# A change to a kernel

A Trainium2 kernel in raw Bass for eight cores. Each change is traced through the code before it is run; then its result is given, and at the end why.

## The inputs

From the reference program:

~~~python
D_MODEL = 2048
BATCH = 4
SEQ = 2048
DEPTH = 2
POOL_WIDTH = D_MODEL // 2
POOL_GROUPS = 4
POOL_GROUP_DIM = POOL_WIDTH // POOL_GROUPS
POOL_WINDOWS = (2, 4, 8, 16)
RWKV_WIDTH = D_MODEL // 2
RWKV_HEAD_DIM = 64
RWKV_HEADS = RWKV_WIDTH // RWKV_HEAD_DIM
DECAY_LORA = 64
AAA_LORA = 64
MV_LORA = 32
RMS_EPS = 1e-6
LNX_EPS = 64e-5
N_SHIFT_COLS = 4 * RWKV_WIDTH + DECAY_LORA + AAA_LORA
N_IN = 2 * POOL_WIDTH + N_SHIFT_COLS + 2 * D_MODEL
def setup_inputs(seed: int = 0) -> dict:
    key = jax.random.key(seed)
    ks = jax.random.split(key, 32)
    f32 = jnp.float32
    nrm = lambda k, shape, s: jax.random.normal(k, shape, f32) * s
    L, Lm = DEPTH, DEPTH - 1
    H, N = RWKV_HEADS, RWKV_HEAD_DIM
    return {
        "x": nrm(ks[0], (BATCH, SEQ, D_MODEL), 1.0),
        "c": nrm(ks[1], (BATCH, D_MODEL), 1.0),
        "w_ada": nrm(ks[2], (L, D_MODEL, 3 * D_MODEL), D_MODEL ** -0.5),
        "b_ada": nrm(ks[3], (L, 3 * D_MODEL), 0.02),
        "g_pre": 1.0 + nrm(ks[4], (L, D_MODEL), 0.05),
        "w_in": nrm(ks[5], (L, D_MODEL, N_IN), D_MODEL ** -0.5),
        "w_pool": nrm(ks[6], (L, POOL_GROUPS, POOL_GROUP_DIM, POOL_GROUP_DIM), POOL_GROUP_DIM ** -0.5),
        "pool_scale": jax.random.uniform(ks[7], (L, POOL_WIDTH), f32, 0.5, 1.5),
        "mu_shift": jax.random.uniform(ks[8], (L, N_SHIFT_COLS), f32, 0.0, 1.0),
        "w_decay_up": nrm(ks[9], (L, DECAY_LORA, RWKV_WIDTH), DECAY_LORA ** -0.5),
        "w0": jax.random.uniform(ks[10], (L, RWKV_WIDTH), f32, -3.0, 1.0),
        "w_aaa_up": nrm(ks[11], (L, AAA_LORA, RWKV_WIDTH), AAA_LORA ** -0.5),
        "a0": nrm(ks[12], (L, RWKV_WIDTH), 0.5),
        "w_mv_down": nrm(ks[13], (Lm, D_MODEL, MV_LORA), D_MODEL ** -0.5),
        "mu_mv": jax.random.uniform(ks[14], (Lm, MV_LORA), f32, 0.0, 1.0),
        "w_mv_up": nrm(ks[15], (Lm, MV_LORA, RWKV_WIDTH), MV_LORA ** -0.5),
        "mv0": nrm(ks[16], (Lm, RWKV_WIDTH), 0.5),
        "k_k": 0.85 + nrm(ks[17], (L, RWKV_WIDTH), 0.05),
        "k_a": 1.0 + nrm(ks[18], (L, RWKV_WIDTH), 0.05),
        "r_k": nrm(ks[19], (L, H, N), 0.1),
        "lnx_g": 1.0 + nrm(ks[20], (L, RWKV_WIDTH), 0.05),
        "lnx_b": nrm(ks[21], (L, RWKV_WIDTH), 0.02),
        "w_br_a": nrm(ks[22], (L, POOL_WIDTH, D_MODEL), POOL_WIDTH ** -0.5),
        "w_br_b": nrm(ks[23], (L, RWKV_WIDTH, D_MODEL), RWKV_WIDTH ** -0.5),
        "w_out": nrm(ks[24], (L, D_MODEL, D_MODEL), D_MODEL ** -0.5),
        "g_post": 1.0 + nrm(ks[25], (L, D_MODEL), 0.05),
    }
~~~

## The kernel

This version passes the check below. Parts that the changes do not touch are left out, as marked.

~~~python
import numpy as np
import concourse.bass as bass
import concourse.mybir as mybir
from concourse.bass_utils import run_bass_kernel_spmd
F32 = mybir.dt.float32
BF16 = mybir.dt.bfloat16
AF = mybir.ActivationFunctionType
ALU = mybir.AluOpType
ENGS = ("pe", "act", "dve", "pool", "sp")
EPOCH = 30000
D = 2048
NT = 2048
NKT = 16
HF = 1024
NIN = 10368
NPROJ = 6272
C0 = float(np.exp(-0.5))
RMS_EPS = 1e-6
LNX_EPS = 64e-5
W = 512
NPR = 8
U0, ZA0, R0, K0, V0, Z0, LO0, GA0 = 0, 1024, 2048, 3072, 4096, 5120, 6144, 6272
CG_PRE, CPSC, CMU, CMU_LO, CMU_MV = 0, 16, 24, 56, 57
CW0, CA0, CMV0, CKK, CKA, CRK, CLG, CLB = 58, 66, 74, 82, 90, 98, 106, 114
CG_POST, CB_ADA = 122, 138
NCOLS = 186
DOMU, DOMU_LO, DOMU_MV = 0, 32, 33
DHW, DHA, DHMV, DKA2, DOKA, DHKK, DNKK, DHPS = 34, 42, 50, 58, 66, 74, 82, 90
NDC = 98
MAGIC = 1597463007.0
class Prog:
# ... lines 32 to 44 left out
    def _sem(self, key):
        if key not in self.sems:
            cm = self.nc.semaphore("s_%s_%s" % (key[0], key[1]))
            h = cm.__enter__()
            self._stack.append(cm)
            self.sems[key] = h
        return self.sems[key]
    def _note(self, waits):
        for (k_, v) in waits:
            if k_ in self.waited:
                self.waited[k_].add(v)
# ... lines 56 to 70 left out
        need = {}
# ... lines 72 to 92 left out
    def _finish(self, tok, eng, reads, writes):
        c = dict(self.seen[eng])
        k, v = tok
        c[k] = v
        self.vc[tok] = c
        for r in reads:
            self.readers.setdefault(r, []).append(tok)
        for w in writes:
            self.last_w[w] = tok
            self.readers[w] = []
# ... lines 103 to 117 left out
    def dma(self, eng, out, in_, semname, reads=(), writes=()):
        if self._defer is not None:
            self._defer.append(("dma", eng, (out, in_, semname), tuple(reads), tuple(writes), (14.0 if semname == "l_dA" else 8.0) if eng == "pool" else 4.0))
            return None
        key = ("dma", semname)
        waits = self._deps(eng, reads, writes, skipkey=key)
        self.dma_cnt[key] = self.dma_cnt.get(key, 0) + 16
        tok = (key, self.dma_cnt[key])
        def fn(e, out=out, in_=in_):
            return e.dma_start(out=out, in_=in_)
        self.q[eng].append((waits, fn, key, 16))
        self._finish(tok, eng, reads, writes)
        return tok
    def ctl(self, kind, arg):
        self._defer.append((kind, arg))
    def merge_streams(self, lists, banks=(), hop=0.12, look=0.1):
        eng_free = {e: 0.0 for e in ENGS}
        kw, kr = {}, {}
# ... lines 136 to 139 left out
        def psk(x):
            return x[:2] in ("pb", "pT")
        def keys(rec):
            rd, wr = [], []
            for r in rec[3]:
                r = r.key if isinstance(r, Hold) else r
                (wr if psk(r) else rd).append(r)
            for w_ in rec[4]:
                wr.append(w_.key if isinstance(w_, Hold) else w_)
            return rd, wr
# ... lines 150 to 227 left out
        return max(eng_free.values())
    def barrier(self, skip=()):
        toks = []
        for e in ENGS:
            if self.cnt[e] > 0:
                toks.append((e, self.cnt[e]))
        for key, val in self.dma_cnt.items():
            if any(key[1].startswith(x) for x in skip):
                continue
            toks.append((key, val))
        for e in ENGS:
            waits = []
            for (k_, v) in toks:
                if e == "pe" and k_ == "pe":
                    continue
                if self.seen[e].get(k_, 0) >= v:
                    continue
                waits.append((k_, v))
                self.seen[e][k_] = v
            if waits:
                self._note(waits)
                self.q[e].append((waits, None, None, 0))
# ... lines 250 to 253 left out
        def semval(k_, v):
            if k_ in rank:
                r = rank[k_][v]
                return self._sem((k_, (r - 1) // EPOCH)), (r - 1) % EPOCH + 1
            return self._sem(k_), v
# ... lines 259 to 276 left out
            def _(e):
                run(e, prog.q["pe"])
            @block.scalar
            def _(e):
                run(e, prog.q["act"])
            @block.vector
            def _(e):
                run(e, prog.q["dve"])
            @block.gpsimd
            def _(e):
                run(e, prog.q["pool"])
            @block.sync
            def _(e):
                run(e, prog.q["sp"])
I32 = mybir.dt.int32
class Hold:
    def __init__(self):
        self.bank = None
    def bind(self, bank):
        self.bank = bank
        self.key = bank[0]
        self.ap = bank[1]
    def v(self, n, fn=None):
        return Lz(self, fn or (lambda a: a[:, 0:n]), n)
class Lz:
    def __init__(self, hold, fn, n):
        self.hold = hold
        self.fn = fn
        self.n = n
def rv(x):
    return x.fn(x.hold.ap) if isinstance(x, Lz) else x
class Arena:
    def __init__(self, ap):
        self.ap = ap
        self.cap = ap.shape[1]
        self.off = 0
    def reset(self, off=0):
        self.off = off
    def take(self, shape, dt):
        n = 1
        for d_ in shape[1:]:
            n *= d_
        units = n * (1 if dt == BF16 else 2)
        units = (units + 15) // 16 * 16
        assert self.off + units <= self.cap, ("arena overflow", self.off, units, self.cap)
        v = self.ap[0:shape[0], self.off:self.off + units]
        self.off += units
        if dt != BF16:
            v = v.bitcast(dt)
        v = v[:, 0:n]
        if len(shape) == 3:
            v = v.rearrange("p (a b) -> p a b", b=shape[2])
        if len(shape) == 4:
            v = v.rearrange("p (a b c) -> p a b c", b=shape[2], c=shape[3])
        return v
class K:
    def __init__(self, nc):
        self.nc = nc
        self.P = Prog(nc)
    def sb(self, name, shape, dt):
        return self.nc.alloc_sbuf_tensor(name, list(shape), dt).ap()
    @staticmethod
    def _n(ap):
        if isinstance(ap, Lz):
            return ap.n
        n = 1
        for d_ in ap.shape[1:]:
            n *= d_
        return n
    def _cd(self, out, eng="dve", mult=1.0):
        n = self._n(out)
        if eng == "act":
            return 0.2 + n / 1200.0
        return 0.165 + n / 960.0 * mult
    def mm(self, out, lhsT, rhs, start, stop, r, w, skip=False):
        self.P.op("pe", lambda e: e.matmul(rv(out), lhsT, rhs, start=start, stop=stop, skip_group_check=skip), r, w,
                  cost=max(64.0, self._n(out)) / 2400.0 * (0.5 if lhsT.shape[0] <= 64 and lhsT.shape[1] <= 64 else 1.0),
                  cls=(lhsT.shape[0] + 63) // 64 * 2 + (lhsT.shape[1] + 63) // 64)
    def tr(self, out, in_, ident, r, w):
        self.P.op("pe", lambda e: e.transpose(rv(out), in_, ident), r, w, cost=0.06, cls=6)
    def act(self, out, in_, func, r, w, bias=None, scale=1.0, accum=None):
        def fn(e):
            kw = {}
            if bias is not None:
                kw["bias"] = bias
            if accum is not None:
                kw["accum_out"] = accum
            return e.activation(out=rv(out), in_=rv(in_), func=func, scale=scale, **kw)
        self.P.op("act", fn, r, w, cost=self._cd(out, "act") + (0.08 if not isinstance(scale, float) else 0.0))
    def tt(self, out, a, b, op, r, w, eng="dve", fast=1.0):
        self.P.op(eng, lambda e: e.tensor_tensor(out=rv(out), in0=rv(a), in1=rv(b), op=op), r, w,
                  cost=self._cd(out, eng, fast))
    def ts1(self, out, a, s, op, r, w, eng="dve", fast=1.0):
        self.P.op(eng, lambda e: e.tensor_single_scalar(out=rv(out), in_=rv(a), scalar=s, op=op), r, w,
                  cost=self._cd(out, eng, fast))
    def ts2(self, out, a, s1, s2, op0, op1, r, w, eng="dve", fast=1.0):
        self.P.op(eng, lambda e: e.tensor_scalar(out=rv(out), in0=rv(a), scalar1=s1, scalar2=s2, op0=op0, op1=op1), r, w,
                  cost=self._cd(out, eng, fast))
    def stt(self, out, a, s, b, op0, op1, r, w, eng="dve"):
        self.P.op(eng, lambda e: e.scalar_tensor_tensor(out=rv(out), in0=rv(a), scalar=s, in1=rv(b), op0=op0, op1=op1),
                  r, w, cost=self._cd(out, eng) + (0.06 if not isinstance(s, float) else 0.0))
    def cp(self, out, in_, r, w, eng="dve", fast=1.0, scale=1.0):
        if eng == "act":
            self.act(out, in_, AF.Copy, r, w, scale=scale)
        else:
            self.P.op(eng, lambda e: e.tensor_copy(out=rv(out), in_=rv(in_)), r, w, cost=self._cd(out, eng, fast))
    def recip(self, out, in_, r, w):
        self.P.op("dve", lambda e: e.reciprocal(out=rv(out), in_=rv(in_)), r, w, cost=self._cd(out, "dve", 6.0))
    def memset(self, ap, val, w, eng="dve"):
        self.P.op(eng, lambda e: e.memset(ap, val), (), w, cost=self._cd(ap, eng, 0.5))
    def scan(self, out, d0, d1, r, w):
        self.P.op("dve", lambda e: e.tensor_tensor_scan(out=out, data0=d0, data1=d1, initial=0.0,
                                                        op0=ALU.mult, op1=ALU.add), r, w, cost=self._cd(out, "dve", 2.0))
    def asel(self, out, in_, pattern, cmp_op, fill, cm, r, w):
        self.P.op("pool", lambda e: e.affine_select(out=out, in_=in_, pattern=pattern, compare_op=cmp_op,
                                                     fill=fill, base=0, channel_multiplier=cm), r, w)
    def dma(self, eng, out, in_, sem, r=(), w=()):
        self.P.dma(eng, out, in_, sem, r, w)
    def newton(self, v, ti, nb, key):
        self.ts1(ti, v.bitcast(I32), 1, ALU.logical_shift_right, [key], [key])
        self.ts2(ti, ti, -1.0, MAGIC, ALU.mult, ALU.add, [key], [key])
        y = ti.bitcast(F32)
        for _ in range(3):
            self.tt(nb, v, y, ALU.mult, [key], [key])
            self.stt(nb, nb, -0.5, y, ALU.mult, ALU.mult, [key], [key])
            self.stt(y, nb, 1.5, y, ALU.add, ALU.mult, [key], [key])
        return y
SCANK = set(("ar", "Wt", "bon", "z2", "DT", "OW", "Hall", "rtp", "bt", "kt", "vb", "kt_tok", "bt_tok", "v_tok", "mRB", "mRK", "mP",
             "mAK", "XAx", "XAa", "ZAz", "ZAa", "f_y", "bxB", "yo0", "yo1", "Hn", "HOW", "vt", "hlB", "n2", "hlE", "cy_k", "cy_v",
             "cy_r", "cy_z", "tmp0", "tmp1", "f_k", "f_v", "f_r", "sg", "S", "tha", "kmod", "Wi", "bxE0", "bxE1", "vfb", "th2"))
STOP = None
NSI = 4 * NPR
ONLY = None
class StopBuild(Exception):
    pass
def build_program():
    nc = bass.Bass("TRN2", target_bir_lowering=False)
    k = K(nc)
    P = k.P
    def din(name, shape, dt=F32):
        return nc.dram_tensor(name, list(shape), dt, kind="ExternalInput").ap()
    x_in = din("x", [NT, D])
    cT_in = din("cT", [128, NKT])
    w_ada = din("w_ada", [2, D, 3 * D])
    w_in = din("w_in", [2, D, NIN])
    w_pool = din("w_pool", [2, 4, 256, 256])
# ... lines 423 to 428 left out
    w_out = din("w_out", [2, D, D])
    cols_in = din("cols", [2, 128, NCOLS])
    msk_in = din("msk", [128, 1])
    cnt2_in = din("cnt2", [128, 16])
    y_out = nc.dram_tensor("y", [HF, D], F32, kind="ExternalOutput").ap()
    sgT = nc.dram_tensor("sgT", [2 * D, NT], BF16, kind="Internal").ap()
    yabT = nc.dram_tensor("yabT", [D, NT], BF16, kind="Internal").ap()
    vfT = nc.dram_tensor("vfT", [1024, NT], F32, kind="Internal").ap()
    xmid = nc.dram_tensor("xmid", [NT, D], F32, kind="Internal").ap()
    ggd = nc.dram_tensor("ggd", [2, 16, 128], F32, kind="Internal").ap()
    cols = [k.sb("cols%d" % l, [128, NCOLS], F32) for l in range(2)]
    dcs = [k.sb("dcs%d" % l, [128, NDC], F32) for l in range(2)]
    modc = [k.sb("modc%d" % l, [128, 48], F32) for l in range(2)]
    gsc = k.sb("gsc", [128, 16], F32)
    cT = k.sb("cTs", [128, NKT], F32)
    thc = k.sb("thc", [128, NKT], F32)
    condT = k.sb("condT", [128, NKT], BF16)
    ident = k.sb("ident", [128, 128], BF16)
    identf = k.sb("identf", [128, 128], F32)
# ... lines 448 to 457 left out
    one16 = k.sb("one16", [128, 16], F32)
    cnt2 = k.sb("cnt2s", [128, 16], F32)
    invc = k.sb("invc", [128, 8, 16], F32)
    msk = k.sb("msks", [128, 1], F32)
    ssq = k.sb("ssq", [128, 64], F32)
    nv = k.sb("nv", [128, 3], F32)
    big = k.sb("big", [128, 102912], BF16)
    TCAP = 102912
    HSZ = 32768
    A = Arena(big)
    pb = [nc.alloc_psum_tensor("pb%d" % i, [128, 512], F32).ap() for i in range(3)]
    pF = nc.alloc_psum_tensor("pF", [128, 1024], F32).ap()
    FA, FB = pF[:, 0:512], pF[:, 512:1024]
    FC = nc.alloc_psum_tensor("pFC", [128, 512], F32).ap()
    BU = nc.alloc_psum_tensor("pBU", [128, 512], F32).ap()
    BY = nc.alloc_psum_tensor("pBY", [128, 512], F32).ap()
    POOLB = [("pb%d" % i, pb[i]) for i in range(3)] + [("pbY", BY)]
    mtmp = A.take([128, 128], F32)
    k.memset(identf, 0.0, ["identf"])
    k.asel(identf, identf, [[-1, 128]], ALU.not_equal, 1.0, 1, ["identf"], ["identf"])
    k.cp(ident, identf, ["identf"], ["ident"])
    for h in range(2):
        hs = slice(h * 64, h * 64 + 64)
        k.cp(idx64[hs, :], identf[hs, hs], ["identf"], ["idx64"])
    for (m, mk_, cmpop, cm, coef) in ((m_su, "m_su", ALU.is_gt, -1, 1), (m_u, "m_u", ALU.is_ge, -1, 1),
                                      (m_sl, "m_sl", ALU.is_gt, 1, -1)):
        k.memset(mtmp, 1.0, ["mtmp"])
        k.asel(mtmp, mtmp, [[coef, 128]], cmpop, 0.0, cm, ["mtmp"], ["mtmp"])
        for h in range(2):
            hs = slice(h * 64, h * 64 + 64)
            k.cp(m[hs, :], mtmp[hs, hs], ["mtmp"], [mk_])
    for (t_, v_, kk) in ((bd1, 1.0, "bd1"), (bdm, -1.0 / 64, "bdm")):
        k.memset(t_, 0.0, [kk])
        k.memset(t_[0:64, 0:64], v_, [kk])
        k.memset(t_[64:128, 64:128], v_, [kk])
    for (t_, v_, kk) in ((sel1, 1.0, "sel1"), (selm, 1.0 / 64, "selm")):
        k.memset(t_, 0.0, [kk])
        k.memset(t_[0:64, 0:1], v_, [kk])
        k.memset(t_[64:128, 1:2], v_, [kk])
    k.memset(smask, 1.0, ["smask"])
    k.memset(smask.rearrange("p (c j) -> p c j", j=64)[:, :, 0:1], 0.0, ["smask"])
    k.memset(ssq, 0.0, ["ssq"])
    k.memset(one16, 1.0, ["one16"])
    k.scan(cnt16, one16, one16, ["one16"], ["cnt16"])
    k.dma("sp", cT, cT_in, "l_c", w=["cT"])
    k.dma("sp", msk, msk_in, "l_msk", w=["msk"])
    k.dma("sp", cnt2, cnt2_in, "l_cnt2", w=["cnt2"])
    for l in range(2):
        k.dma("sp", cols[l], cols_in[l], "l_cols%d" % l, w=["cols%d" % l])
    for g in range(4):
        for i, (c_, ck_) in enumerate(((cnt16, "cnt16"), (cnt2, "cnt2"))):
            k.ts1(invc[:, i * 4 + g, :], c_, float(2 ** (g + 1)), ALU.min, [ck_], ["invc"])
    k.recip(invc, invc, ["invc"], ["invc"])
    k.act(thc, cT, AF.Tanh, ["cT"], ["thc"], scale=0.5)
    k.stt(thc, thc, 1.0, cT, ALU.add, ALU.mult, ["thc", "cT"], ["thc"])
    k.ts1(condT, thc, 0.5, ALU.mult, ["thc"], ["condT"])
    for l in range(2):
        ck, dk = "cols%d" % l, "dcs%d" % l
        k.ts2(dcs[l][:, DOMU:DOMU + 34], cols[l][:, CMU:CMU + 34], -1.0, 1.0, ALU.mult, ALU.add, [ck], [dk])
        k.ts1(dcs[l][:, DHW:DHW + 24], cols[l][:, CW0:CW0 + 24], 0.5, ALU.mult, [ck], [dk])
        k.ts1(dcs[l][:, DKA2:DKA2 + 8], cols[l][:, CKA:CKA + 8], 0.5, ALU.mult, [ck], [dk])
        k.ts2(dcs[l][:, DOKA:DOKA + 8], cols[l][:, CKA:CKA + 8], -0.5, 1.0, ALU.mult, ALU.add, [ck], [dk])
        k.ts1(dcs[l][:, DHKK:DHKK + 8], cols[l][:, CKK:CKK + 8], 0.5, ALU.mult, [ck], [dk])
        k.ts1(dcs[l][:, DNKK:DNKK + 8], cols[l][:, CKK:CKK + 8], -1.0, ALU.mult, [ck], [dk])
        k.ts1(dcs[l][:, DHPS:DHPS + 8], cols[l][:, CPSC:CPSC + 8], 0.5, ALU.mult, [ck], [dk])
    P.barrier()
    def col(l, c):
        return cols[l][:, c:c + 1]
    def dc(l, c):
        return dcs[l][:, c:c + 1]
    def stage_end(tag):
        if STOP == tag:
            P.barrier()
            raise StopBuild()
    def load_cols(dst, src, c0, wd, sem, key):
        v = src.rearrange("(kt p) n -> p kt n", p=128)
        for q4 in range(4):
            k.dma("pool", dst[:, q4 * 4:(q4 + 1) * 4, 0:wd], v[:, q4 * 4:(q4 + 1) * 4, c0:c0 + wd], sem, w=[key])
    def s1_norm(tt_, xs, xk, junk, xnb, xnk):
        k.act(junk, xs, AF.Square, [xk], ["junk", "ssq%d" % (tt_ % 2)], accum=ssq[:, tt_:tt_ + 1])
        nk = "nv"
        k.ts2(nv[:, 0:1], ssq[:, tt_:tt_ + 1], 1.0 / D, RMS_EPS, ALU.mult, ALU.add, ["ssq%d" % (tt_ % 2)], [nk])
        y = k.newton(nv[:, 0:1], nv[:, 1:2].bitcast(I32), nv[:, 2:3], nk)
        k.ts1(xnb, xs, y, ALU.mult, [xk, nk], [xnk], fast=0.5)
    def s1_tr(tt_, xnb, xnk, hT, banks):
        for hf in range(2):
            pk, pt = banks[hf]
            ptb = pt.bitcast(BF16).rearrange("p (f t) -> p f t", t=128)
            for j in range(8):
                ft = hf * 8 + j
                k.tr(ptb[:, j, :], xnb[:, ft * 128:(ft + 1) * 128], ident, [xnk, "ident"], [pk])
            k.cp(hT[:, hf * 8:hf * 8 + 8, tt_ * 128:(tt_ + 1) * 128], ptb[:, 0:8, :], [pk],
                 ["hT%d" % (tt_ // 4)], eng=("act" if hf else "dve"))
    def s1_mod(l, hT, tb):
        for ft in range(NKT):
            v = hT[:, ft, tb * 512:(tb + 1) * 512]
            if ft % 3 == 2:
                k.act(v, v, AF.Identity, ["hT%d" % tb, "gsc", "modc%d" % l], ["hTm%d_%d" % (tb, ft)],
                      bias=modc[l][:, ft:ft + 1], scale=gsc[:, ft:ft + 1])
            else:
                k.ts2(v, v, gsc[:, ft:ft + 1], modc[l][:, ft:ft + 1], ALU.mult, ALU.add,
                      ["hT%d" % tb, "gsc", "modc%d" % l], ["hTm%d_%d" % (tb, ft)], fast=0.5)
    def mk_gsc(l):
        k.stt(gsc, modc[l][:, 16:32], 1.0, cols[l][:, CG_PRE:CG_PRE + 16], ALU.add, ALU.mult,
              ["modc%d" % l, "cols%d" % l], ["gsc"])
    def streams(*fns):
        out = []
        for f in fns:
            P._defer = []
            f()
            out.append(P._defer)
            P._defer = None
        return out
    def phase0(hT, pre):
        A.reset(HSZ)
        NCH = 4
        wch = [A.take([128, 4096], BF16) for _ in range(NCH)]
        xt = [A.take([128, D], F32) for _ in range(3)]
        xnb = [A.take([128, D], BF16) for _ in range(2)]
        junk = A.take([128, D], BF16)
        assert A.off <= TCAP - 7680
        def ldc(kt):
            s_ = kt % NCH
            for hf in range(2):
                k.dma("pool", wch[s_][:, hf * 2048:(hf + 1) * 2048],
                      w_ada[0][kt * 128:(kt + 1) * 128, hf * 2048:(hf + 1) * 2048], "l_wch%d" % s_, w=["wch%d" % s_])
        def adamm():
            for kt in range(NCH):
                ldc(kt)
            for kt in range(NKT):
                s_ = kt % NCH
                for c in range(32):
                    k.mm(BU[:, c:c + 1], wch[s_][:, c * 128:(c + 1) * 128], condT[:, kt:kt + 1], kt == 0 and c == 0,
                         kt == NKT - 1 and c == 31, ["wch%d" % s_, "condT"], ["pbU"])
                if kt + NCH < NKT:
                    ldc(kt + NCH)
            pre()
            k.tt(modc[0][:, 0:32], BU[:, 0:32], cols[0][:, CB_ADA:CB_ADA + 32], ALU.add, ["pbU", "cols0"], ["modc0"])
            mk_gsc(0)
        def xs_():
            for tt_ in range(16):
                s_ = tt_ % 3
                k.dma("sp", xt[s_], x_in[tt_ * 128:(tt_ + 1) * 128, :], "l_xt%d" % s_, w=["xt%d" % s_])
                s1_norm(tt_, xt[s_], "xt%d" % s_, junk, xnb[tt_ % 2], "xnb%d" % (tt_ % 2))
                s1_tr(tt_, xnb[tt_ % 2], "xnb%d" % (tt_ % 2), hT, (("pbFA", FA), ("pbFB", FB)))
        P.merge_streams(streams(adamm, xs_))
        for tb in range(4):
            s1_mod(0, hT, tb)
        P.barrier(("l_pw", "l_dw", "l_lw", "l_wmvd"))
    def main_phase(l, hT, off):
        ck, dk = "cols%d" % l, "dcs%d" % l
        A.reset(off)
        NPW, ND = 4, 3
        top = off + TCAP - HSZ
        A.reset(top - (1024 + 512 + 3 * 2048))
        lw = A.take([128, 1024], BF16)
        wmvd = A.take([128, 16, 32], BF16)
        pw = [A.take([128, 16, 128], BF16) for _ in range(2)]
        dw = [A.take([128, 16, 128], BF16)]
        assert A.off == top
        A.reset(off)
        T = {}
        T["lw2"] = A.take([128, 1024], BF16) if l == 0 else None
# ... lines 621 to 651 left out
        def g_el():
            T["n2"] = A.take([128, 8], F32)
            T["hlE"] = A.take([128, 2, 8], BF16)
            T["cy"] = A.take([128, 4], F32)
            T["tmp"] = [A.take([128, W], F32) for _ in range(2)]
            for nm in ("f_k", "f_v", "f_r", "sg", "S_", "tha", "kmod", "th2"):
                T[nm] = A.take([128, W], F32)
            T["bxE"] = [A.take([128, W], BF16) for _ in range(2)]
            T["vfb"] = A.take([128, W], F32) if l == 1 else None
        def g_fill():
            pw.extend(A.take([128, 16, 128], BF16) for _ in range(NPW - 2))
            dw.extend(A.take([128, 16, 128], BF16) for _ in range(ND - 1))
            T["tw"] = A.take([128, NT], BF16)
            T["dA"] = A.take([128, NT], BF16) if l == 0 else None
# ... lines 666 to 677 left out
        else:
            g_fill()
            g_el()
            g_scan()
        assert A.off <= top - (1024 + 512 + 3 * 2048), (A.off, top)
        ST, NP = T["ST"], [T["NP0"], T["NP1"]]
        (bt, kt_, vb, kt_tok, bt_tok, v_toks, mRBs, mRKs, mAK, XA, ZAs, mM, f_y, bxB, yo, Hn, HOW, vt, hlB) = (
# ... lines 685 to 696 left out
        def isfull(tb):
            return l == 0 or tb >= 2
        def load_pw(i):
            p, nm = seq[i]
            load_cols(pw[i % NPW], w_in[l], wbase[nm] + p * 128, 128, "l_pw%d" % (i % NPW), "pw%d" % (i % NPW))
# ... lines 702 to 704 left out
        def preload():
            load_cols(dw[0], w_in[l], LO0, 128, "l_dw0", "dw0")
            k.dma("pool", lw[0:64, :], w_du[l], "l_lw", w=["lw"])
            if l == 1:
                k.dma("pool", lw[64:128, :], w_au[l], "l_lw", w=["lw"])
            if l == 1:
                k.dma("pool", wmvd, w_mvd[0].rearrange("(kt p) n -> p kt n", p=128), "l_wmvd", w=["wmvd"])
            for i in range(2):
                load_pw(i)
        def hk(tb):
            return "hT%d" % tb
        def shift_evict(H, out, outk, mucol, omcol, cyc, cyk, tb, ti, parts=128):
            ps = slice(0, parts)
            k.act(tmp[ti], H.v(W), AF.Copy, [H, dk], ["tmp%d" % ti], scale=omcol)
            k.stt(out[:, 1:W], H.v(W - 1, lambda a: a[:, 0:W - 1]), mucol, tmp[ti][:, 1:W], ALU.mult, ALU.add,
                  [H, ck, "tmp%d" % ti], [outk])
            k.stt(out[:, 0:1], cyc, mucol, tmp[ti][:, 0:1], ALU.mult, ALU.add, [cyk, ck, "tmp%d" % ti], [outk])
            if tb < 3:
                k.act(cyc, H.v(1, lambda a: a[:, W - 1:W]), AF.Copy, [H, "msk"], [cyk], scale=(msk if tb == 1 else 1.0))
        def bcast_split(v, hl, vk, hk_):
            k.cp(hl[:, 0, :], v, [vk], [hk_])
            k.tt(hl[:, 1, :], v, hl[:, 0, :], ALU.subtract, [vk, hk_], [hk_])
        def bcast_mm(outf, hl, hk_, w):
            for b in range(4):
                for h in range(2):
                    hs_ = slice(h * 64, h * 64 + 64)
                    for q in range(2):
                        j = 2 * b + h
                        k.mm(outf(hs_, b), hl[:, q, j:j + 1].to_broadcast([128, 64]), ident, q == 0, q == 1, [hk_, "ident"], w)
        def prelude():
            if l == 0:
                k.memset(lw[64:128, :], 0.0, ["lwz"])
                k.memset(T["lw2"][0:64, :], 0.0, ["lw2z"])
                k.dma("pool", T["lw2"][64:128, :], w_au[l], "l_lw2", w=["lw2"])
            for i in range(2, NPW):
                load_pw(i)
            if l == 1:
                for q in range(4):
                    k.dma("pool", wmvu[q * 32:(q + 1) * 32, :], w_mvu[0], "l_wmvu", w=["wmvu"])
            k.memset(cy[:, 0:1], 0.0, ["cy_k"])
            for tb in range(4):
                H = Hold()
                P.ctl("alloc", H)
                for kt in range(NKT):
                    k.mm(H.v(W), dw[0][:, kt, :], hT[:, kt, tb * W:(tb + 1) * W], kt == 0, kt == NKT - 1, ["dw0", hk(tb)], [H])
                shift_evict(H, f_r, "f_r", col(l, CMU_LO), dc(l, DOMU_LO), cy[:, 0:1], "cy_k", tb, tb % 2)
                P.ctl("free", H)
                k.act(tw[0:64, tb * W:(tb + 1) * W], f_r[0:64, :], AF.Tanh, ["f_r"], ["tw"])
                k.cp(tw[64:128, tb * W:(tb + 1) * W], f_r[64:128, :], ["f_r"], ["tw"], eng="act")
                P.ctl("mark", "pre%d" % tb)
            if l == 1:
                H, H2 = Hold(), Hold()
                P.ctl("alloc", H)
                P.ctl("alloc", H2)
                k.memset(cy[:, 1:2], 0.0, ["cy_v"])
                for tb in range(4):
                    qs = slice(tb * 32, tb * 32 + 32)
                    for kt in range(NKT):
                        k.mm(H.v(W, lambda a, qs=qs: a[qs, 0:W]), wmvd[:, kt, :], hT[:, kt, tb * W:(tb + 1) * W],
                             kt == 0, kt == NKT - 1, ["wmvd", hk(tb)], [H])
                    if tb > 0:
                        for kt in range(NKT):
                            k.mm(H2.v(1, lambda a, qs=qs: a[qs, 0:1]), wmvd[:, kt, :], hT[:, kt, tb * W - 1:tb * W],
                                 kt == 0, kt == NKT - 1, ["wmvd", hk(tb - 1)], [H2])
                        k.act(cy[qs, 1:2], H2.v(1, lambda a, qs=qs: a[qs, 0:1]), AF.Copy, [H2, "msk"], ["cy_v"],
                              scale=(msk[qs, :] if tb == 2 else 1.0))
                shift_evict(H, mv4, "mv4", col(l, CMU_MV), dc(l, DOMU_MV), cy[:, 1:2], "cy_v", 3, 0)
                P.ctl("free", H)
                P.ctl("free", H2)
        phs = {}
        def sP1():
            gi = 0
            prelude()
            P.ctl("mark", "prel")
            for si in range(NSI):
                p, tb = divmod(si, 4)
                s_ = si % 2
                full = isfull(tb)
                for ni, nm in enumerate(names):
# ... lines 784 to 786 left out
                    if ni < 2 or full:
# ... lines 788 to 790 left out
                        if l == 1 and tb == 2 and ni >= 2:
                            H = Hold()
                            P.ctl("alloc", H)
                            for kt in range(NKT):
                                k.mm(H.v(1), pw[slot][:, kt, :], hT[:, kt, HF - 1:HF], kt == 0, kt == NKT - 1, [wk, hk(1)], [H])
                            k.act(cy[:, ni:ni + 1], H.v(1), AF.Copy, [H, "msk"], ["cy_" + nm], scale=msk)
                            P.ctl("free", H)
                        H = phs.setdefault((si, nm), Hold())
                        P.ctl("alloc", H)
                        for kt in range(NKT):
                            k.mm(H.v(W), pw[slot][:, kt, :], hT[:, kt, tb * W:(tb + 1) * W], kt == 0, kt == NKT - 1,
                                 [wk, hk(tb)], [H])
                        if tb == 3 and wi + NPW < len(seq):
                            load_pw(wi + NPW)
                        P.ctl("mark", "Pm%s%d" % (nm, si))
                    elif tb == 3 and wi + NPW < len(seq):
                        load_pw(wi + NPW)
        def sP2():
            gi = 0
            P.ctl("need", "prel")
            for si in range(NSI):
# ... lines 812 to 814 left out
                for ni, nm in enumerate(names):
                    if tb == 0:
                        k.memset(cy[:, ni:ni + 1], 0.0, ["cy_" + nm])
                    if ni < 2 or full:
                        P.ctl("need", "Pm%s%d" % (nm, si))
                        H = phs.setdefault((si, nm), Hold())
# ... lines 821 to 828 left out
                        P.ctl("free", H)
                        P.ctl("mark", "Pe%d" % gi)
                        gi += 1
                    P.ctl("mark", "P%s%d" % (nm, si))
        def sE1():
            for si in range(NSI):
# ... lines 835 to 845 left out
                def v3(x):
                    return x.rearrange("p (c t) -> p c t", t=64)
                if p == 0:
                    P.ctl("need", "pre3")
                H = Hold()
# ... lines 851 to 857 left out
                H = Hold()
# ... lines 859 to 887 left out
                H = Hold()
# ... lines 889 to 897 left out
        def sE2():
            for si in range(NSI):
# ... lines 900 to 910 left out
                def v3(x):
                    return x.rearrange("p (c t) -> p c t", t=64)
# ... lines 913 to 917 left out
                else:
                    q = slice(tb * 32, tb * 32 + 32)
                    H = Hold()
# ... lines 921 to 938 left out
                if full:
                    if si >= 2:
                        P.ctl("need", "B%d" % (si - 2))
                    H = Hold()
# ... lines 943 to 954 left out
        def un(h, c):
            return h * 4 + c // 2
        def halfs(c):
            return slice((c % 2) * 64, (c % 2) * 64 + 64)
        def hds(h):
            return slice(h * 64, h * 64 + 64)
        Fu = pF.rearrange("p (u x) -> p u x", x=128)
        FKEYS = ["pbFA", "pbFB"]
# ... lines 963 to 979 left out
                def bank(h):
                    return FKEYS[h]
# ... lines 982 to 1113 left out
                    def yv(h, c, Hy=Hy):
                        return Hy.v(64, lambda a: a[hds(h), c * 64:(c + 1) * 64])
# ... lines 1116 to 1131 left out
        def sB2():
            for si in range(NSI):
# ... lines 1134 to 1143 left out
                if full:
# ... lines 1145 to 1157 left out
                    H = Hold()
# ... lines 1159 to 1184 left out
        def dload(i):
            kind, a_, b_ = ditems[i]
            s_ = (i + 1) % ND
            src = w_in[l]
            c0 = {"u": U0 + (2 * a_ + b_) * 128, "z": ZA0 + (2 * a_ + b_) * 128, "g": GA0 + a_ * 128}[kind]
            load_cols(dw[s_], src, c0, 128, "l_dw%d" % s_, "dw%d" % s_)
        dhs = {}
        def dgroups():
            n = 0
            for i, (kind, a_, b_) in enumerate(ditems):
                for tb in tbs:
                    if kind == "u" and l == 1 and tb == 2:
                        yield n, i, kind, a_, b_, tb, "carry"
                        n += 1
                    yield n, i, kind, a_, b_, tb, "main"
                    n += 1
                    if kind == "z":
                        yield n, i, kind, a_, b_, tb, "pool"
                        n += 1
        def sD1():
# ... lines 1205 to 1208 left out
            for n, i, kind, a_, b_, tb, part in dgroups():
                s_ = (i + 1) % ND
                wk = "dw%d" % s_
                tsl = slice(tb * W, (tb + 1) * W)
                if n >= 2:
                    P.ctl("need", "De%d" % (n - 2))
                if kind == "z" and b_ == 0 and tb == tbs[0] and part == "main":
                    k.dma("pool", wpl, w_pool[l, a_].rearrange("(ck p) d -> p ck d", p=128), "l_wpl", w=["wpl"])
                H = dhs.setdefault(n, Hold())
                if part == "pool":
                    P.ctl("need", "Du%d" % a_)
                    P.ctl("alloc", H)
# ... lines 1221 to 1223 left out
                else:
                    sl_, tk, w_ = (tsl, hk(tb), W) if part == "main" else (slice(HF - 16, HF), hk(1), 16)
                    P.ctl("alloc", H)
                    for kt in range(NKT):
                        k.mm(H.v(w_), dw[s_][:, kt, :], hT[:, kt, sl_], kt == 0, kt == NKT - 1, [wk, tk], [H])
                    if part == "main" and tb == 3 and i + ND < len(ditems):
                        dload(i + ND)
                P.ctl("mark", "Dm%d" % n)
        def sD2():
            sti = 0
            for n, i, kind, a_, b_, tb, part in dgroups():
                tsl = slice(tb * W, (tb + 1) * W)
                P.ctl("need", "Dm%d" % n)
                H = dhs.setdefault(n, Hold())
                if kind == "g":
# ... lines 1239 to 1242 left out
                    k.act(st[q], tD, AF.Copy, ["tD"], ["st%d" % q], bias=0.5, scale=0.5)
                    k.dma("sp", sgT[a_ * 128:(a_ + 1) * 128, tsl], st[q], "s_st%d" % q, r=["st%d" % q])
                elif part == "carry":
                    k.act(ub[:, 0:16], H.v(16), AF.Copy, [H, "msk"], ["ub"], scale=msk)
                    P.ctl("free", H)
                elif kind == "u":
# ... lines 1249 to 1251 left out
                    elif not (l == 1 and tb == 2):
                        k.act(ub[:, 0:16], ub[:, W:W + 16], AF.Copy, ["ub", "msk"], ["ub"], scale=(msk if tb == 2 else 1.0))
                    k.cp(ub[:, 16:16 + W], H.v(W), [H], ["ub"], eng="act")
                    P.ctl("free", H)
# ... lines 1256 to 1271 left out
                    if b_ == 1 and tb == 3:
                        P.ctl("mark", "Du%d" % a_)
                elif part == "main":
                    zq = sA[:, 0:W]
# ... lines 1276 to 1278 left out
                else:
# ... lines 1280 to 1283 left out
                    P.ctl("free", H)
                    k.dma("sp", yabT[dt_ * 128:(dt_ + 1) * 128, tsl], st[q], "s_st%d" % q, r=["st%d" % q])
                P.ctl("mark", "De%d" % n)
        def run(pf):
            lists = streams(*(f for i_, f in enumerate((sB1,sF,sB2,sE1,sE2,sP2,sP1,sA_,sD2,sD1)) if ONLY is None or i_ in ONLY))
            def keys(ls):
                o = set()
                for lst in ls:
                    for rec in lst:
                        if rec[0] in ("op", "dma"):
                            o.update(x for x in rec[3] + rec[4] if isinstance(x, str) and x[:2] != "pb" and x[:3] != "PE:")
                return o
            scan_keys = set(x for x in keys(lists[:5]) if x.split("@")[0] in SCANK or x[:2] in ("NP", "mM", "Ha"))
            def sS():
                P.ctl("need", "B%d" % (NSI - 1))
                pf(sorted(scan_keys))
            lists += streams(sS)
            P.merge_streams(lists, POOLB)
            P.barrier(("l_wab", "l_wo"))
        return preload, run
    def s5(l, Yoff, Moff, Woff, hTn, pre_next):
        tbs = range(4) if l == 0 else (2, 3)
        tts = range(16) if l == 0 else range(8, 16)
        xsrc = x_in if l == 0 else xmid
        A.reset(Yoff)
        Y = [A.take([128, 16, 512], BF16) for _ in range(4)]
        mrgT = big[:, Moff:Moff + HSZ].rearrange("p (a b) -> p a b", b=NT)
        A.reset(Woff)
        wab = [A.take([128, 16, 512], BF16) for _ in range(2)]
        wo0 = A.take([128, 16, 512], BF16)
        off2 = A.off
        gga = [A.take([128, 512], BF16) for _ in range(2)]
        ggb = [A.take([128, 512], BF16) for _ in range(2)]
# ... lines 1317 to 1323 left out
        def ld_ab(cgp, xk=()):
            s_ = cgp % 2
            xk = list(xk)
            for q2 in range(2):
                k.dma("pool", wab[s_][:, q2 * 4:q2 * 4 + 4, :], va[:, q2 * 4:q2 * 4 + 4, cgp * 512:(cgp + 1) * 512], "l_wab%d" % s_, w=["wab%d" % s_] + xk)
                k.dma("pool", wab[s_][:, 8 + q2 * 4:12 + q2 * 4, :], vb_[:, q2 * 4:q2 * 4 + 4, cgp * 512:(cgp + 1) * 512], "l_wab%d" % s_, w=["wab%d" % s_] + xk)
        def ld_o(n, dst, key, xk=()):
            for q4 in range(4):
                k.dma("pool", dst[:, q4 * 4:(q4 + 1) * 4, :], vo[:, q4 * 4:(q4 + 1) * 4, n * 512:(n + 1) * 512], "l_wo%d" % n, w=[key] + list(xk))
        def pf(xk):
            ld_ab(0, xk)
            ld_ab(1, xk)
            ld_o(0, wo0, "wo0", xk)
        if pre_next == "pf":
            return pf
        k.tt(ggc, modc[l][:, 32:48], cols[l][:, CG_POST:CG_POST + 16], ALU.mult, ["modc%d" % l, "cols%d" % l], ["ggc"])
        k.mm(BY[0:16, 0:128], ggc, identf, True, True, ["ggc", "identf"], ["pbY"])
        k.cp(ggr, BY[0:16, 0:128], ["pbY"], ["ggr"])
        k.dma("sp", ggd[l], ggr, "s_ggd", r=["ggr"], w=["ggd"])
        for tb in tbs:
            for hf in range(2):
                k.dma("sp", Y[tb][:, hf * 8:hf * 8 + 8, :],
                      yabT[hf * HF:(hf + 1) * HF, tb * W:(tb + 1) * W].rearrange("(kt p) t -> p kt t", p=128),
                      "l_Y%d" % tb, w=["Y%d" % tb])
        wo = [(wo0, "wo0")]
        it = 0
        bks = [("pb0", pb[0]), ("pb1", pb[1]), ("pb2", pb[2]), ("pbFA", FA), ("pbFB", FB), ("pbFC", FC)]
        last = 3
        for cgp in range(4):
            wb = wab[cgp % 2]
            wk = "wab%d" % (cgp % 2)
            for tb in tbs:
                for cb in range(4):
                    c = cgp * 4 + cb
                    i2 = it % 2
                    sl = slice(tb * 512, (tb + 1) * 512)
                    k.dma("sp", gga[i2], sgT[c * 128:(c + 1) * 128, sl], "l_ga%d" % i2, w=["ga%d" % i2])
                    k.dma("sp", ggb[i2], sgT[D + c * 128:D + (c + 1) * 128, sl], "l_gb%d" % i2, w=["gb%d" % i2])
                    ka, pa = bks[(2 * it) % 6]
                    kb, pb_ = bks[(2 * it + 1) % 6]
                    it += 1
                    for kt in range(8):
# ... lines 1366 to 1380 left out
        stage_end("%d:S5a" % l)
        P.barrier()
        A.reset(Yoff + 3 * 8192)
        xt0 = A.take([128, D], F32)
        xt1 = A.take([128, D], F32)
        A.reset(Woff)
        gg = A.take([128, D], F32)
        osb = [A.take([128, D], F32) for _ in range(2)]
        assert A.off <= Woff + 2 * 8192 + 8192
        A.reset(off2)
        xt = [xt0, xt1]
        A.reset(off2)
        xnb = A.take([128, D], BF16)
        junk = A.take([128, 512], F32)
# ... lines 1395 to 1407 left out
        for n_, tt_ in enumerate(tts):
# ... lines 1409 to 1442 left out
    try:
        hT0 = big[:, 0:HSZ].rearrange("p (a b) -> p a b", b=NT)
        MO = TCAP - HSZ
# ... lines 1446 to 1461 left out
_NC_CACHE = {}
def _pack_cols(inp, l):
    c = np.zeros((128, NCOLS), np.float32)
    def put(c0, vec):
        v = np.asarray(vec, np.float32).reshape(-1)
        n = v.shape[0] // 128
        c[:, c0:c0 + n] = v.reshape(n, 128).T
# ... lines 1469 to 1475 left out
    if l >= 1:
        put(CMV0, inp["mv0"][l - 1])
        put(CMU_MV, np.tile(np.asarray(inp["mu_mv"][l - 1], np.float32), 4))
# ... lines 1479 to 1486 left out
def kernel(**inputs):
# ... lines 1488 to 1491 left out
    cols = np.stack([_pack_cols(inp, 0), _pack_cols(inp, 1)], axis=0)
# ... lines 1493 to 1506 left out
    ramp = np.tile(np.arange(1, 17, dtype=np.float32)[None, :], (128, 1))
    for core in range(8):
# ... lines 1509 to 1511 left out
        xb = np.asarray(inp["x"][b], np.float32)
# ... lines 1513 to 1522 left out
~~~

## The check

Each version is built for the chip and then run in the instruction-level simulator with its race detector on. The run must end, and the outputs must be finite and agree with the reference within bounds. A version can fail by a data race, a semaphore race, a deadlock, NaN or inf, wrong values, a read of memory that it has not written, or a refusal by the build. The simulator fills memory that was never written with NaN and refuses most reads of bytes that still belong to an earlier tile. The race detector takes semaphore waits and drains, with what follows from them, as order. Queue order serves between TensorE's matmuls and transposes, except in the row-tile case below; on another engine it does not order a compute instruction's write after an earlier compute instruction's read, whatever the distance. It also counts as data races, when nothing orders them, two engines on one PSUM bank and 32-partition quadrant, reads included; two matmuls from different row tiles of one tiling mode into one bank and quadrant; and two Pool instructions in which different Q7 cores both read or both write the same 16 partitions, the cores being counted from each operand's start partition. A wait on an engine's compute instruction covers its earlier compute instructions. Most reads of SBUF or PSUM bytes last written under another tensor's name are refused, padding included.

## Change 1, to the kernel above

~~~diff
--- before.py
+++ after.py
@@ -472,6 +472,31 @@
     BU = nc.alloc_psum_tensor("pBU", [128, 512], F32).ap()
     BY = nc.alloc_psum_tensor("pBY", [128, 512], F32).ap()
     POOLB = [("pb%d" % i, pb[i]) for i in range(3)] + [("pbY", BY)]
+    NCH, NXT = 4, 8
+    A.reset(HSZ)
+    wch = [A.take([128, 4096], BF16) for _ in range(NCH)]
+    xt = [A.take([128, D], F32) for _ in range(NXT)]
+    xnb0 = [A.take([128, D], BF16) for _ in range(2)]
+    junk0 = A.take([128, D], BF16)
+    assert A.off <= TCAP - 7680 - 256
+    def ldc(kt):
+        s_ = kt % NCH
+        for hf in range(2):
+            k.dma("pool", wch[s_][:, hf * 2048:(hf + 1) * 2048],
+                  w_ada[0][kt * 128:(kt + 1) * 128, hf * 2048:(hf + 1) * 2048], "l_wch%d" % s_, w=["wch%d" % s_])
+    def ldx(tt_):
+        s_ = tt_ % NXT
+        k.dma("sp", xt[s_], x_in[tt_ * 128:(tt_ + 1) * 128, :], "l_xt%d" % s_, w=["xt%d" % s_])
+    k.dma("sp", cT, cT_in, "l_c", w=["cT"])
+    k.dma("sp", msk, msk_in, "l_msk", w=["msk"])
+    k.dma("sp", cnt2, cnt2_in, "l_cnt2", w=["cnt2"])
+    for l in range(2):
+        k.dma("sp", cols[l], cols_in[l], "l_cols%d" % l, w=["cols%d" % l])
+    for i in range(NCH):
+        ldc(i)
+    for i in range(NXT):
+        ldx(i)
+    A.reset(TCAP - 7680 - 256)
     mtmp = A.take([128, 128], F32)
     k.memset(identf, 0.0, ["identf"])
     k.asel(identf, identf, [[-1, 128]], ALU.not_equal, 1.0, 1, ["identf"], ["identf"])
@@ -496,14 +521,9 @@
         k.memset(t_[64:128, 1:2], v_, [kk])
     k.memset(smask, 1.0, ["smask"])
     k.memset(smask.rearrange("p (c j) -> p c j", j=64)[:, :, 0:1], 0.0, ["smask"])
-    k.memset(ssq, 0.0, ["ssq"])
+    k.memset(ssq, 0.0, ["ssq0", "ssq1"])
     k.memset(one16, 1.0, ["one16"])
     k.scan(cnt16, one16, one16, ["one16"], ["cnt16"])
-    k.dma("sp", cT, cT_in, "l_c", w=["cT"])
-    k.dma("sp", msk, msk_in, "l_msk", w=["msk"])
-    k.dma("sp", cnt2, cnt2_in, "l_cnt2", w=["cnt2"])
-    for l in range(2):
-        k.dma("sp", cols[l], cols_in[l], "l_cols%d" % l, w=["cols%d" % l])
     for g in range(4):
         for i, (c_, ck_) in enumerate(((cnt16, "cnt16"), (cnt2, "cnt2"))):
             k.ts1(invc[:, i * 4 + g, :], c_, float(2 ** (g + 1)), ALU.min, [ck_], ["invc"])
@@ -520,7 +540,6 @@
         k.ts1(dcs[l][:, DHKK:DHKK + 8], cols[l][:, CKK:CKK + 8], 0.5, ALU.mult, [ck], [dk])
         k.ts1(dcs[l][:, DNKK:DNKK + 8], cols[l][:, CKK:CKK + 8], -1.0, ALU.mult, [ck], [dk])
         k.ts1(dcs[l][:, DHPS:DHPS + 8], cols[l][:, CPSC:CPSC + 8], 0.5, ALU.mult, [ck], [dk])
-    P.barrier()
     def col(l, c):
         return cols[l][:, c:c + 1]
     def dc(l, c):
@@ -569,21 +588,7 @@
             P._defer = None
         return out
     def phase0(hT, pre):
-        A.reset(HSZ)
-        NCH = 4
-        wch = [A.take([128, 4096], BF16) for _ in range(NCH)]
-        xt = [A.take([128, D], F32) for _ in range(3)]
-        xnb = [A.take([128, D], BF16) for _ in range(2)]
-        junk = A.take([128, D], BF16)
-        assert A.off <= TCAP - 7680
-        def ldc(kt):
-            s_ = kt % NCH
-            for hf in range(2):
-                k.dma("pool", wch[s_][:, hf * 2048:(hf + 1) * 2048],
-                      w_ada[0][kt * 128:(kt + 1) * 128, hf * 2048:(hf + 1) * 2048], "l_wch%d" % s_, w=["wch%d" % s_])
         def adamm():
-            for kt in range(NCH):
-                ldc(kt)
             for kt in range(NKT):
                 s_ = kt % NCH
                 for c in range(32):
@@ -594,15 +599,22 @@
             pre()
             k.tt(modc[0][:, 0:32], BU[:, 0:32], cols[0][:, CB_ADA:CB_ADA + 32], ALU.add, ["pbU", "cols0"], ["modc0"])
             mk_gsc(0)
-        def xs_():
+        def xa():
             for tt_ in range(16):
-                s_ = tt_ % 3
-                k.dma("sp", xt[s_], x_in[tt_ * 128:(tt_ + 1) * 128, :], "l_xt%d" % s_, w=["xt%d" % s_])
-                s1_norm(tt_, xt[s_], "xt%d" % s_, junk, xnb[tt_ % 2], "xnb%d" % (tt_ % 2))
-                s1_tr(tt_, xnb[tt_ % 2], "xnb%d" % (tt_ % 2), hT, (("pbFA", FA), ("pbFB", FB)))
-        P.merge_streams(streams(adamm, xs_))
-        for tb in range(4):
-            s1_mod(0, hT, tb)
+                s_ = tt_ % NXT
+                if tt_ >= 2:
+                    P.ctl("need", "xb%d" % (tt_ - 2))
+                s1_norm(tt_, xt[s_], "xt%d" % s_, junk0, xnb0[tt_ % 2], "xnb%d" % (tt_ % 2))
+                if tt_ + NXT < 16:
+                    ldx(tt_ + NXT)
+                P.ctl("mark", "xa%d" % tt_)
+        def xb():
+            bks = ((("pbFA", FA), ("pbFB", FB)), (("pbFC", FC), ("pb0", pb[0])))
+            for tt_ in range(16):
+                P.ctl("need", "xa%d" % tt_)
+                s1_tr(tt_, xnb0[tt_ % 2], "xnb%d" % (tt_ % 2), hT, bks[tt_ % 2])
+                P.ctl("mark", "xb%d" % tt_)
+        P.merge_streams(streams(xb, xa, adamm))
         P.barrier(("l_pw", "l_dw", "l_lw", "l_wmvd"))
     def main_phase(l, hT, off):
         ck, dk = "cols%d" % l, "dcs%d" % l
@@ -743,10 +755,13 @@
                     k.dma("pool", wmvu[q * 32:(q + 1) * 32, :], w_mvu[0], "l_wmvu", w=["wmvu"])
             k.memset(cy[:, 0:1], 0.0, ["cy_k"])
             for tb in range(4):
+                if l == 0:
+                    P.ctl("need", "mod%d" % tb)
                 H = Hold()
                 P.ctl("alloc", H)
                 for kt in range(NKT):
-                    k.mm(H.v(W), dw[0][:, kt, :], hT[:, kt, tb * W:(tb + 1) * W], kt == 0, kt == NKT - 1, ["dw0", hk(tb)], [H])
+                    k.mm(H.v(W), dw[0][:, kt, :], hT[:, kt, tb * W:(tb + 1) * W], kt == 0, kt == NKT - 1,
+                         ["dw0", hk(tb)] + (["hTm%d_%d" % (tb, kt)] if l == 0 else []), [H])
                 shift_evict(H, f_r, "f_r", col(l, CMU_LO), dc(l, DOMU_LO), cy[:, 0:1], "cy_k", tb, tb % 2)
                 P.ctl("free", H)
                 k.act(tw[0:64, tb * W:(tb + 1) * W], f_r[0:64, :], AF.Tanh, ["f_r"], ["tw"])
@@ -1297,6 +1312,12 @@
             def sS():
                 P.ctl("need", "B%d" % (NSI - 1))
                 pf(sorted(scan_keys))
+            def sM():
+                for tb in range(4):
+                    s1_mod(0, hT, tb)
+                    P.ctl("mark", "mod%d" % tb)
+            if l == 0:
+                lists = streams(sM) + lists
             lists += streams(sS)
             P.merge_streams(lists, POOLB)
             P.barrier(("l_wab", "l_wo"))
~~~

### Trace

1. The diff, hunk by hunk.
 - H1: before the constants, arena `A` is reset to HSZ. `wch` (4), `xt` (now 8), `xnb0` (2) and `junk0` are taken; `ldc`/`ldx` are defined. The small loads, 4 `ldc` and 8 `ldx` are issued at once. `mtmp` moves to TCAP-7936.
 - H2: the `ssq` memset names "ssq0","ssq1"; the small loads leave their old place.
 - H3: the setup `P.barrier()` is removed.
 - H4: the allocations and first `ldc` calls leave `phase0`.
 - H5: `xs_` splits into `xa` (norm) and `xb` (transposes, banks FA/FB and FC/pb0). `s1_mod` leaves `phase0`.
 - H6: the layer 0 prelude needs "mod%d" and reads keys "hTm%d_%d".
 - H7: `sM` runs `s1_mod` as a new first stream of the layer 0 main phase.

2. Space in H1, in 2-byte units. HSZ = 32768; `wch` 4·4096 = 16384 gives 49152; `xt` 8·4096 = 32768 gives 81920; `xnb0` 4096 gives 86016; `junk0` 2048 gives 88064. The assert bound is 102912-7680-256 = 94976, so it holds with 6912 units spare. `mtmp` is 128 F32 = 256 units, [94976, 95232). `preload` fills lw 1024 + wmvd 512 + 3·2048 = 7680 units ending at `top`, which is TCAP for off = HSZ; that starts at 95232. None of these overlaps `mtmp`. Formerly `mtmp` lay at offset 0, in hT's own bytes, and only the barrier protected it; now hT at [0, 32768) meets no setup bytes.

3. The removed barrier. What did it order, and does a key replace it?
 - `ident`: `k.cp(ident, identf, ["identf"], ["ident"])` writes "ident"; `k.tr` in `s1_tr` reads `[xnk, "ident"]`. Covered.
 - `condT`: written by `ts1` under "condT"; `adamm` mm reads "condT". Covered.
 - `cols0`: written by DMA under "cols0"; read by the `modc0` add and by `mk_gsc` under "cols0". Covered.
 - `ssq`: the memset covers both keys; Square at tt 0 writes "ssq0", at tt 1 "ssq1". Under the old name "ssq" nothing would have ordered the memset against the accumulator write; the rename supplies it.
 - `nv`: columns 0, 1 and 2 are each written by `ts2`/`newton` before being read.
 - bd1, selm, smask, invc and dcs are used in the main phase, behind the barrier that still ends `phase0`.
 Each early reader therefore has a keyed wait.

4. Early DMAs. `_defer` is None during setup, so they go straight to the queues. `ldc(0..3)` puts 8 cast loads on Pool, the engine that casts need; two share each "l_wch%d", so the token is 32, and a reader waiting for 32 has both halves. `asel` follows on the same Pool queue, touching identf and mtmp under keys. cT, cnt2 and cols now load before their unchanged readers in program order. Five more `l_xt` semaphores are added; the printed DMA names are a few dozen, and the core has 256, of which some are reserved.

5. `xt` recycling. Slot = tt mod 8. tt 0 reads xt0 by Square (ACT) and by `ts1` (DVE), then `ldx(8)` writes key "xt0" later in the same stream and depends on both readers. tt 7: `ldx(15)` into xt7. tt 8 reads xt0 after the second load, token 32 on l_xt0. tt 15 loads nothing. Each slot has one DMA in flight at a time, so no count can be met by a different load.

6. `xa` against `xb`. Keys follow the emission order of the merged streams, so cross-stream reuse needs marks. tt 0: xb needs xa0, so xnb0 is written first. tt 2: xa needs xb0, so the overwrite of xnb[0] comes after the transposes reading it. tt 15: xa needs xb13; xb15 needs xa15. Can this cycle? xa(t) waits on xb(t-2), which waits on xa(t-2): strictly earlier, so no.

7. Banks. tt even uses FA, FB; tt odd uses FC, pb0, each [128,512] F32 = 2 KiB = 1024 bf16 = 8 transposes of 128. The output pairs are aligned, as the Trainium skill requires for 2-byte transposes. Evictions read under the same bank key as the transposes write, DVE for half 0 and ACT for half 1 in different banks; the transposes two tiles later wait on that key. `adamm` uses only BU. pb0 is a pool bank only in the main phase, after the barrier, since this merge passes no banks. Eight banks exist: pb 3, pF 2, FC, BU, BY. No collision.

8. `s1_mod` deferred to `sM`. It writes `hT[:, ft, tb*512:...]` in place, 64 slices, ft%3==2 on ACT and the rest on DVE, each under "hTm tb_ft". Its inputs hT, gsc and modc0 are complete behind the `phase0` barrier. The prelude for tb: `need mod tb` makes those writes emitted, and mm kt reads "hTm%d_%d" (tb, kt), so it waits for exactly its slice. tb 0 kt 0: DVE; kt 2: ACT; tb 3 kt 15: DVE. All 64 keys are read.

9. Other readers of hT name only `hk(tb)`. Do they race with `s1_mod`? `sP1` emits its matmuls after `prelude()` in its own stream, hence later on the PE queue; PE has by then waited on all 64 writes, and what follows a wait is ordered. `sD1` is another stream, and its lines 1205 to 1208 are left out. The printed part limits them: `dload(i)` writes `dw[(i+1) % 3]`, so item 2 goes to dw[0], the prelude's weights; the loop loads only `i + ND`, so items 0 to 2 must be loaded before it. Loading item 2 ahead of the prelude's matmuls in emission order would have replaced dw0 and spoiled the passing kernel. So `sD1` must already stand behind the prelude before its first matmul, and these then follow all waits on PE.

10. `sA_` is left out. A write to modc0 there would be keyed with `sM`'s reads. Layer 0's gsc is also keyed.

11. List positions. `scan_keys` takes `lists[:5]` before `lists = streams(sM) + lists`, so the prefetch's key set is unchanged. `sM` has no need and allocates no bank, so "mod0".."mod3" always arrive; the prelude's need stands before its `alloc`, so no bank is held while waiting. For l == 1 neither the need nor the keys are added.

12. Arena state and names. `phase0` no longer resets `A`, but `main_phase` and `s5` each begin with `A.reset`. `s5` binds its own `xt`, `xnb` and `junk` locally, so the outer names are not captured by mistake. `ldx` and `ldc` called inside streams are deferred through `P.dma`, as before.

13. Weighing. No certain fault appears. The riskiest new access is `sD1`'s matmul read of hT without an hTm key; it is closed by the dw0 reuse, which forces that stream behind the prelude, together with the PE waits of the prelude. The removed barrier is replaced by keys for every early reader, and the space fits. The forecast is a pass, with the remaining doubt in the unseen lines of `sD1` and `merge_streams`.

Verdict before the run: it passes the check (chance of passing: 86 in 100).

### Result

The version passed the check. It also gave the right result on a Trainium2 chip.

## Why change 1 passed

A near version failed with a data race:

~~~text
RaceCondition: Single-core race (core 0)
WRITE(ssq) without proper synchronization with prior op WRITE(ssq) which is Activation instruction #2, but this WRITE is only synchronized with Activation instructions through #0.
Prior Instruction I-43844 : ACT Activation out=[dt.bfloat16@big_set+86016:[[102912, 128], [1, 2048]], dt.float32@ssq_set:[[64, 128], [1, 1]]] in=[dt.float32@big_set+24576:[[51456, 128], [1, 2048]], 0, 1, 0] func=ActivationFunctionType.Square  update:S[s_act_0]++1
Current Instruction I-50843 : DVE Memset out=[dt.float32@ssq_set:[[64, 128], [1, 64]]] mode=Const constant=0 
~~~

From that version to this one:

~~~diff
--- before.py
+++ after.py
@@ -522,5 +522,5 @@
     k.memset(smask, 1.0, ["smask"])
     k.memset(smask.rearrange("p (c j) -> p c j", j=64)[:, :, 0:1], 0.0, ["smask"])
-    k.memset(ssq, 0.0, ["ssq"])
+    k.memset(ssq, 0.0, ["ssq0", "ssq1"])
     k.memset(one16, 1.0, ["one16"])
     k.scan(cnt16, one16, one16, ["one16"], ["cnt16"])
~~~

The riskiest place is the setup without its `P.barrier()`: every setup write that phase 0 touches now needs a shared key or a chain of keyed waits. `k.memset(ssq, 0.0, ["ssq0", "ssq1"])` is the exposed case. It clears all 64 columns on DVE, and `s1_norm` lets ACT write one column through `accum=ssq[:, tt_:tt_ + 1]` under "ssq0" or "ssq1".

The near version kept the key "ssq", which no Square names. Its message pairs exactly these: Activation #2, a Square from `big_set+24576` (float32 units, the first `xt`) into `big_set+86016` (`junk0`) with an accumulator output in column 0 of `ssq_set`, against the DVE memset of all 64 columns. The rule, from the check, is that a DVE write and an ACT write to the same bytes need a semaphore wait; queue order on each engine gives none between them. The only differing line is that memset's key list.

In the earlier kernel the lines `k.memset(ssq, 0.0, ["ssq"])` and the Square stood too. The setup barrier, which made each engine wait for the others' counts, protected them there. With both keys, the first Square on each parity follows the memset's write. `_deps` is left out, so how keys become waits is inferred from `_finish` and the two runs.

The trace in hindsight. The forecast was right. Step 3 decided it: it named the memset against the accumulator write and the rename that orders them, which the near version's message confirms. The same message's offsets bear out step 2's sums (24576 float32 = 49152 units, and 86016).

Step 2 is false in "only the barrier protected it": the DVE copies that read `mtmp` precede the `ts1` writing `xnb`, and the transposes and hT evictions wait on that `ts1`, a chain that ordered those bytes as well.

Steps 9 and 10 rested on left-out lines of `sD1` and `sA_`; the result settles that no reader of hT raced in the simulated run, but not by which line.

To carry over. When a setup barrier is removed from a kernel that orders work by string keys, check for each setup write that the later writers and readers of those bytes use the same key, or are ordered after it by a chain of keyed waits or a barrier that remains, an accumulator output on another engine included.
